# A change to a kernel

A Trainium2 kernel in raw Bass. Each change is traced through the code before it is run; then its result is given, and at the end why.

## The inputs

From the reference program:

~~~python
D_MODEL = 1024
BATCH = 1
SEQ = 512
DEPTH = 1
DEC_BATCH = 1
DEC_SEQ = 64
PAST_LEN = 512
CHUNK = 64
Q_BLOCK = 128
EPS = 1e-6
SSM_HEADS = 16
SSM_HEAD_DIM = 64
SSM_INNER = SSM_HEADS * SSM_HEAD_DIM
SSM_GROUPS = 2
SSM_STATE = 128
CONV_W = 4
CONV_DIM = SSM_INNER + 2 * SSM_GROUPS * SSM_STATE
SB_HEADS = 8
SB_HEAD_DIM = 64
SB_INNER = SB_HEADS * SB_HEAD_DIM
MEM_LEN = 256
MEM_HEADS = 4
MEM_HEAD_DIM = D_MODEL // MEM_HEADS
MOE_GROUPS = 4
EXPERTS_PER_GROUP = 4
N_EXPERTS = MOE_GROUPS * EXPERTS_PER_GROUP
TOP_K_INNER = 2
D_FF_EXPERT = 512
IN_SIZES = (SSM_INNER, CONV_DIM, SSM_HEADS, SB_INNER, SB_INNER, SB_INNER, D_MODEL, D_MODEL)
IN_COLS = sum(IN_SIZES)
kernel_name = "hybrid_ssd_stickbreak_hmoe_stream_step"
~~~

The reference program's inputs, by name, type and shape:

~~~text
x_prompt: float32 [1, 512, 1024]
x_sample: float32 [1, 64, 1024]
cache_sb_k: float32 [1, 1, 512, 8, 64]
cache_sb_v: float32 [1, 1, 512, 8, 64]
state_ssm: float32 [1, 1, 16, 64, 128]
state_conv: float32 [1, 1, 3, 1536]
cache_mem_k: float32 [1, 1, 256, 4, 256]
cache_mem_v: float32 [1, 1, 256, 4, 256]
mem_prompt: float32 [1, 256, 1024]
norm_mix: float32 [1, 1024]
w_in: float32 [1, 1024, 6160]
conv_w: float32 [1, 4, 1536]
conv_b: float32 [1, 1536]
dt_bias: float32 [1, 16]
a_log: float32 [1, 16]
d_skip: float32 [1, 16]
ssm_norm: float32 [1, 1024]
w_ssm_br: float32 [1, 1024, 1024]
w_sb_br: float32 [1, 512, 1024]
w_out: float32 [1, 1024, 1024]
norm_mem_q: float32 [1, 1024]
norm_mem_kv: float32 [1, 1024]
w_mem_q: float32 [1, 1024, 1024]
w_mem_kv: float32 [1, 1024, 2048]
w_mem_o: float32 [1, 1024, 1024]
norm_ffn: float32 [1, 1024]
w_group_router: float32 [1, 1024, 4]
w_expert_router: float32 [1, 1024, 16]
w_gate_e: float32 [1, 16, 1024, 512]
w_up_e: float32 [1, 16, 1024, 512]
w_down_e: float32 [1, 16, 512, 1024]
norm_final: float32 [1024]
~~~

## The kernel

This version passes the check below. Parts that the changes do not touch are left out, as marked.

~~~python
from contextlib import ExitStack
import numpy as np
import concourse.bass as bass
from concourse import mybir
F32 = mybir.dt.float32
F32R = mybir.dt.float32r
U32 = mybir.dt.uint32
BF16 = mybir.dt.bfloat16
ACT = mybir.ActivationFunctionType
ALU = mybir.AluOpType
AX = mybir.AxisListType
P = 128
D = 1024
KD = D // P
LP, LS = 512, 64
T = LP + LS
CH = [(0, 128), (128, 128), (256, 128), (384, 128), (512, 64)]
NC_ = len(CH)
# ... lines 19 to 21 left out
MH, MHD, ML = 4, 256, 256
NE, FF, TOPG, EPG = 16, 512, 4, 4
CONV_C = 12
# ... lines 25 to 30 stand in the diff
WT = 2048
NMRAW, NMHI = 8, 6
NXG = 4
class Arena:
    def __init__(self, nc, words):
        self.nc, self.words, self.at, self.count = nc, words, 0, 0
        self.base = -(-nc.sbuf_base // 32) * 32
        self.offset, self.twin = {}, {}
    def mark(self):
        return self.at
    def back(self, at):
        self.at = at
# ... lines 43 to 51 left out
    def view(self, *shape):
        return shaped(self.flat(int(np.prod(shape))), shape)
    def half(self, *shape):
        return shaped(self.flat((int(np.prod(shape)) + 1) // 2, BF16), shape)
# ... lines 56 to 64 left out
        return bass.AP(tensor=self.twin[name], offset=ap.offset, ap=ap.ap)
# ... lines 66 to 74 left out
def encoder_step(nc, I, O):
    ctx = ExitStack()
    with ctx:
        sem_names = []
        def sem(name):
            assert name not in sem_names
            sem_names.append(name)
            return ctx.enter_context(nc.semaphore(name))
        WORDS = 53200
        A = Arena(nc, WORDS)
        r32 = A.rounded
        ps = ctx.enter_context(nc.psum_tensor("ps", [P, 8 * 512], F32))
        bank = lambda b, n=1: ps[:, b * 512:(b + n) * 512]
        def pair(b, np_=P):
            return bank(b, 2)[:np_].rearrange("p (h n) -> p h n", h=2)[:, :, 0:T // 2]
# ... lines 90 to 102 stand in the diff
        ONES = A.view(P)
        VT = A.view(100)
        CTXT = A.view(36)
# ... lines 106 to 119 left out
        MSLOT = [A.view(WT) for _ in range(6)]
        A.back(ring)
        OSLOT = [A.view(2 * WT) for _ in range(3)]
        base = A.mark()
# ... lines 124 to 126 left out
        spot = A.mark()
# ... lines 128 to 135 left out
        KR = A.view(NC_, 512)
# ... lines 137 to 144 left out
        PKR = A.view(4, 512)
# ... lines 146 to 220 left out
        A.back(late + 2 * KD * ML)
# ... lines 222 to 226 left out
        A.back(late)
        XNR = A.view(NC_, D)
        OT_2 = A.view(KD, P)
        A.back(base)
        MSLOT += [A.view(WT) for _ in range(6)]
        spot = A.mark()
        A.back(NC_ * D)
# ... lines 234 to 240 stand in the diff
        HET = [A.view(4, P) for _ in range(2)]
        IOTA = A.half(P)
        ECAP = A.view(NE)
        W4 = A.view(4)
        TW = A.half(NC_, NE, 5)
# ... lines 246 to 258 stand in the diff
        POSB = A.half(NC_, NE)
        SG, HE = A.view(FF), A.view(FF)
        HETH = [A.view(4, P) for _ in range(2)]
        CNT = A.view(NE)
# ... lines 263 to 268 stand in the diff
        FLAG = A.view(2)
        PC = A.view(NC_)
        TWO = A.half(NC_, 5)
# ... lines 272 to 274 left out
        assert A.at <= late + NC_ * D
# ... lines 276 to 285 left out
        late_stored = sem("late_stored")
# ... lines 287 to 290 left out
        dp_psum = sem("dp_psum")
        ss_ready, rl_ready, ri_ready, xn_ready, tp_psum, ht_ready = (
            sem(n) for n in ("ss_ready", "rl_ready", "ri_ready", "xn_ready", "tp_psum", "ht_ready"))
        N_A, N_G, N_I, N_F = 0, 7, 12, 17
# ... lines 295 to 336 left out
        def split_high(act, n):
# ... lines 338 to 340 left out
            nc.scalar.copy(w_hi(n), tile_view(RAW[n % NRAW], n)).then_inc(wh_ready, 1)
        def split_low(dve, n):
            dve.wait_ge(wh_ready, n + 1)
            raw = tile_view(RAW[n % NRAW], n)
            nc.vector.tensor_tensor(r32(raw), raw, w_hi(n), ALU.subtract).then_inc(wl_ready, 1)
        A_HT, A_YSB, A_ZS, A_MG, A_MT, A_HT2, A_OT = 0, 5, 6, 14, 22, 23, 28
        def act_high(hi, src):
            nc.scalar.copy(r32(hi), src).then_inc(ah_ready, 1)
        def act_low(dve, count, src, hi):
            dve.wait_ge(ah_ready, count)
            nc.vector.tensor_tensor(r32(src), src, r32(hi), ALU.subtract).then_inc(al_ready, 1)
# ... lines 352 to 378 left out
        for first, count, psum, groups in ((W_K, 4, kv_psum, NC_), (W_Q, 2, q_psum, 2), (W_X, 6, xb_psum, 2),
                                           (W_Z, 4, zt_psum, 2), (W_DT, 1, dt_psum, 1), (W_O, 4, wo_psum, NC_),
                                           (W_KV, 8, mkv_psum, 2), (W_MQ, 4, q_psum, 4), (W_MO, 4, mo_psum, NC_)):
# ... lines 382 to 387 left out
        wr_loaded, hn_stored = sem("wr_loaded"), sem("hn_stored")
        lg_psum, route, route_exp, pos_psum, g_ready, g_psum = (
            sem(n) for n in ("lg_psum", "route", "route_exp", "pos_psum", "g_ready", "g_psum"))
        route_const, idx_ready, gains_loaded = sem("route_const"), sem("idx_ready"), sem("gains_loaded")
        mring_loaded = [sem(f"mring_loaded{i}") for i in range(NMRAW)]
        xg_loaded = [sem(f"xg_loaded{i}") for i in range(NXG)]
        y_stored = [sem(f"y_stored{i}") for i in range(2)]
        (gt_psum, gt_ready, ew_used, sg_ready, he_ready, het_psum, het_ready, yo_ready) = (
# ... lines 396 to 402 stand in the diff
        U_ = 10
        OFF = [0, 512, 1024, 896]
        NEVER = -1.0e4
        def keycols(u, kc):
            if u < SBH:
                return OFF[kc], LP - kc * P
            return kc * 256, 256
        def out_dma(eng, dst, src, done=out_stored):
            eng.dma_start(dst, src).then_inc(done, 16)
            if done is out_stored:
                stored[0] += 1
        def norm_stat(i, src, n, scratch):
# ... lines 415 to 417 left out
            nc.scalar.activation(RL[:n, sl], SS[:n, sl], ACT.Ln, scale=1.0 / D, bias=CST[:n, 0:1]).then_inc(rl_ready, 1)
            nc.scalar.wait_ge(rl_ready, i + 1)
            nc.scalar.activation(RI[:n, sl], RL[:n, sl], ACT.Exp, scale=-0.5).then_inc(ri_ready, 1)
        def norm_scale(dve, i, src, n, dst, reused):
            dve.wait_ge(ri_ready, i + 1)
            if reused:
                dve.wait_ge(tp_psum, i - 1)
            nc.vector.tensor_scalar(dst, src, RI[:n, i:i + 1], None, ALU.mult).then_inc(xn_ready, 1)
        def norm_banks(i, b0):
            return bank(b0 + 2 * (i % 2), 2).rearrange("p (c n) -> p c n", c=KD)
        def norm_turn(pe, i, src, n, b0):
            pe.wait_ge(xn_ready, i + 1)
            if i >= 2:
                pe.wait_ge(ht_ready, i - 1)
            for c in range(KD):
                last = nc.tensor.transpose(norm_banks(i, b0)[:, c, 0:n], src[:, c * P:(c + 1) * P], IDENT[:n, :n])
            last.then_inc(tp_psum, 1)
        def norm_gain(dve, i, gain, n, b0, dst):
            dve.wait_ge(tp_psum, i + 1)
            nc.vector.tensor_tensor(dst, norm_banks(i, b0)[:, :, 0:n], bc(gain.unsqueeze(2), [P, KD, n]),
                                    ALU.mult).then_inc(ht_ready, 1)
# ... lines 439 to 445 stand in the diff
        def go(dve, ins):
            route_count[0] += 1
            rstep(dve, route_count[0], ins)
        def router_prepare(dve):
# ... lines 450 to 455 stand in the diff
            assert route_count[0] == route_logits + m - 1
            go(dve, nc.vector.tensor_copy(LG[:n, m, :], bank(3)[:n, 32 * m:32 * m + 20]))
        def one_hot(dve, e, buf):
            nc.vector.tensor_tensor(buf, bc(IOTA.unsqueeze(1), [P, NC_, P]),
                                    bc(POSB[:, :, e:e + 1], [P, NC_, P]), ALU.is_equal).then_inc(g_ready, 1)
        def row_index(dve, e0, e1):
            slots = bank(7)[:, 5 * e0:5 * e1].rearrange("p (e n) -> p e n", n=5)
            go(dve, nc.vector.tensor_copy(TMP2[:, 0, e0:e1], slots[:, :, 0]))
            nc.vector.scalar_tensor_tensor(out=IDX.bitcast(U32)[:, e0:e1], in0=TMP2[:, 0, e0:e1], scalar=float(P),
                                           in1=slots[:, :, 1], op0=ALU.mult, op1=ALU.add).then_inc(idx_ready, 1)
        def route_dve(dve):
            v = nc.vector
            b3 = lambda a: bc(a.unsqueeze(2), [P, NC_, 4])
            g4 = lambda a: a.rearrange("p c (g k) -> p c g k", g=4)
            of_k = lambda a: bc(a.unsqueeze(2), [P, NC_, 4, 4])
# ... lines 471 to 477 stand in the diff
                go(dve, v.tensor_tensor(oh, eq, b3(RF), ALU.is_equal))
            go(dve, v.tensor_reduce(MX, lgg, AX.X, ALU.max))
            go(dve, v.tensor_tensor(EQ, lgg, b3(MX), ALU.is_equal))
            first_largest(EQ, OHG)
            go(dve, v.tensor_tensor(g4(S1), g4(le), of_g(OHG), ALU.mult))
            go(dve, v.tensor_reduce(LSEL, S1.rearrange("p c (g k) -> p c k g", g=4), AX.X, ALU.add))
            go(dve, v.tensor_reduce(MA, LSEL, AX.X, ALU.max))
            go(dve, v.tensor_tensor(EQ, LSEL, b3(MA), ALU.is_equal))
            first_largest(EQ, OH1)
            go(dve, v.scalar_tensor_tensor(out=L2, in0=OH1, scalar=-BIG, in1=LSEL, op0=ALU.mult, op1=ALU.add))
            go(dve, v.tensor_reduce(MB, L2, AX.X, ALU.max))
# ... lines 489 to 496 left out
            dve.wait_ge(hn_stored, 16 * NC_)
            dve.wait_ge(tp_psum, N_I + NC_)
# ... lines 499 to 532 left out
        def gates_out(dve, e0, e1):
# ... lines 534 to 537 left out
            v.tensor_tensor(GATE[:, e0:e1], GATE2[:, e0:e1], slots[:, :, 4], ALU.add).then_inc(idx_ready, 1)
# ... lines 539 to 541 left out
        def group_out(dve, g):
            dve.wait_ge(g_psum, 4 + g)
            row_index(dve, *GROUPS[g])
            gates_out(dve, *GROUPS[g])
        def rows_step(dve):
# ... lines 547 to 549 left out
            go(dve, v.tensor_scalar(POSM, POSM, -1.0, None, ALU.add))
            go(dve, v.tensor_scalar(TMP2, POSP, float(P), None, ALU.is_ge))
            for j in range(2, NC_):
                go(dve, v.scalar_tensor_tensor(out=TMP2, in0=POSP, scalar=float(P * j), in1=TMP2, op0=ALU.is_ge, op1=ALU.add))
            go(dve, v.scalar_tensor_tensor(out=POSP, in0=TMP2, scalar=float((NE - 1) * P), in1=POSP, op0=ALU.mult, op1=ALU.add))
            go(dve, v.tensor_tensor(POSP, POSP, bc(ECAP.unsqueeze(1), [P, NC_, NE]), ALU.add))
# ... lines 556 to 562 stand in the diff
            t0, n = CH[m]
            if m == 0:
                pe.wait_ge(wr_loaded, 96)
            if m:
                pe.wait_ge(route, route_logits + m - 1)
            pe.wait_ge(ht_ready, N_I + m + 1)
            for k in range(KD):
                last = nc.tensor.matmul(bank(3)[:n, 32 * m:32 * m + 20], HT[:, k, t0:t0 + n], WR[:, k, :],
                                        start=(k == 0), stop=(k == KD - 1))
            last.then_inc(lg_psum, 1)
        def slot_rows(pe, e, buf, c0, c1):
            for c in range(NC_):
                last = nc.tensor.matmul(bank(7)[:, 5 * e + c0:5 * e + c1], buf[0:CH[c][1], c, :],
                                        TW[0:CH[c][1], c, e, c0:c1], start=(c == 0), stop=(c == NC_ - 1))
            return last
        def route_pe(pe):
            router_scores(pe, NC_ - 1)
            pe.wait_ge(route, route_mask)
            for c in range(NC_ + 1):
                for c2 in range(min(c + 1, NC_)):
                    n = CH[c2][1]
                    last = nc.tensor.matmul(bank(7)[:, 128 + 16 * c:144 + 16 * c], (TSTR_B if c2 == c else ONES_B)[0:n, :],
                                            MK[0:n, c2, :], start=(c2 == 0), stop=(c2 == min(c, NC_ - 1)))
            last.then_inc(pos_psum, 1)
            pe.wait_ge(g_ready, 1)
            slot_rows(pe, 0, GM[0], 0, 2).then_inc(g_psum, 1)
            pe.wait_ge(g_ready, 3)
            slot_rows(pe, 1, GM[1], 0, 2)
            slot_rows(pe, 2, GM[2], 0, 2).then_inc(g_psum, 1)
            pe.wait_ge(idx_ready, 2)
        def route_gates(pe):
            pe.wait_ge(route, route_steps["gates"])
            for e in range(3):
# ... lines 596 to 606 stand in the diff
            w = I[name][0, e].rearrange("(p k) f -> p k f", p=P)
            nk = w.shape[1] // 2
            first_half[name, e] = len(E_TILES)
            for h in range(2):
                E_TILES.append(w[:, h * nk:(h + 1) * nk, :])
# ... lines 612 to 628 left out
        def expert_high(act, t):
# ... lines 630 to 634 left out
            nc.scalar.copy(e_hi(t), e_raw(t)).then_inc(wh_ready, 1)
        def expert_low(dve, t):
# ... lines 637 to 639 left out
            nc.vector.tensor_tensor(e_lo(t), e_raw(t), e_hi(t), ALU.subtract).then_inc(wl_ready, 1)
# ... lines 641 to 645 left out
        def experts_sp(sp):
            sp.wait_ge(mo_psum, 1)
            sp.wait_ge(late_stored, 16 * 4)
            sp.dma_start(GF, I["norm_ffn"].to_broadcast([P, D])).then_inc(gains_loaded, 16)
            for m, (t0, n) in enumerate(CH):
                sp.wait_ge(xn_ready, N_I + m + 1)
                sp.dma_start(hn_rows[t0:t0 + n, :], XNR[:n, m, :]).then_inc(hn_stored, 16)
            sp.wait_ge(mo_psum, 4 * NC_)
            for t in range(NT):
                if t == 4:
                    sp.wait_ge(ht_ready, N_I + NC_)
                    sp.wait_ge(xg_loaded[0], 16)
                if t >= NMRAW:
                    sp.wait_ge(ew_used, t - NMRAW + 1)
                sp.dma_start(e_raw(t), E_TILES[t]).then_inc(mring_loaded[t % NMRAW], 16)
                if t == 20:
                    sp.dma_start(NF, I["norm_final"].rearrange("(a d) -> a d", a=1).to_broadcast([P, D])).then_inc(gains_loaded, 16)
        def turn_tokens(src):
            rows = src.rearrange("t (p k) -> t k p", k=KD)
# ... lines 665 to 671 left out
        def turn_hidden(he):
            rows = he.rearrange("t (p k) -> t k p", k=4)
# ... lines 674 to 699 left out
        def experts_pe(pe):
            def turn(e):
                pe.wait_ge(xg_loaded[e % NXG], 16 * (e // NXG + 1))
                if e:
                    pe.wait_ge(al_ready, a_tokens(e - 1))
                turn_tokens(XG[e % NXG]).then_inc(gt_psum, 1)
            def rows(name, e, b, h):
# ... lines 707 to 711 left out
            for e in range(NE):
# ... lines 713 to 718 left out
                if e + 1 < NE:
                    pe.wait_ge(al_ready, a_tokens(e + 1))
                    pe.wait_ge(sg_ready, e + 1)
                    rows("w_gate_e", e + 1, 2, 0)
# ... lines 723 to 727 left out
                turn_hidden(HE).then_inc(het_psum, 1)
                if e + 1 < NE:
                    rows("w_gate_e", e + 1, 2, 1)
# ... lines 731 to 740 stand in the diff
                if e:
                    act.wait_ge(he_ready, e)
                nc.scalar.activation(SG, bank(2), ACT.Silu).then_inc(sg_ready, 1)
# ... lines 744 to 752 left out
            for e in range(NE):
# ... lines 754 to 763 left out
                if e + 1 < NE:
                    silu(e + 1)
# ... lines 766 to 782 stand in the diff
                                        ALU.subtract).then_inc(al_ready, 1)
            for t in range(4):
# ... lines 785 to 788 left out
            for e in range(NE):
                t = 6 + 6 * e
                if e + 1 < NE:
# ... lines 792 to 797 stand in the diff
                dve.wait_ge(ew_used, used("w_up_e", e))
                if e:
                    dve.wait_ge(het_psum, e)
                nc.vector.tensor_tensor(HE, bank(3), SG, ALU.mult).then_inc(he_ready, 1)
                dve.wait_ge(ah_ready, a_hidden(e))
                nc.vector.tensor_tensor(r32(HET[e % 2]), bank(4).rearrange("p (c n) -> p c n", c=4), r32(HETH[e % 2]),
                                        ALU.subtract).then_inc(al_ready, 1)
# ... lines 805 to 807 left out
                if e < len(GROUPS):
                    group_one_hots(dve, e)
                for i in range(1, 5):
# ... lines 811 to 816 stand in the diff
                    pool.wait_ge(idx_ready, e + 1)
                for g, (e0, _) in enumerate(GROUPS):
                    if e == e0:
                        pool.wait_ge(idx_ready, 4 + 2 * g)
                if e >= NXG:
                    pool.wait_ge(gt_psum, e - NXG + 1)
# ... lines 823 to 836 stand in the diff
            return OSLOT[i].rearrange("p (k f) -> p k f", f=FF if i < 2 else D)
# ... lines 838 to 844 stand in the diff
        def overflow_pool(e, j):
            nc.gpsimd.wait_ge(idx_ready, 14 + nth(e, j, 4))
            nc.gpsimd.indirect_dma_start(XG[0], None, hn_rows, bass.IndirectOffsetOnAxis(ap=IDXO.bitcast(U32), axis=0)
# ... lines 848 to 853 stand in the diff
                last = pe.matmul(bank(7)[:, 0:5], GM[0][0:n, c, :], TWO[0:n, c, :], start=(c == 0), stop=(c == NC_ - 1))
            last.then_inc(g_psum, 1)
            pe.wait_ge(xg_loaded[0], 16 * (NE // NXG) + nth(e, j, 16))
            turn_tokens(XG[0]).then_inc(gt_psum, 1)
            pe.wait_ge(gt_ready, nth(e, j))
# ... lines 859 to 861 left out
            pe.wait_ge(he_ready, NE + nth(e, j))
            turn_hidden(HE).then_inc(het_psum, 1)
            pe.wait_ge(het_ready, nth(e, j))
            expert_down(HET[0], oview(2)).then_inc(ew_used, 1)
        def overflow_dve(e, j):
            dve = nc.vector
            dve.tensor_scalar(PC.unsqueeze(2), POSM[:, :, bass.ds(e, 1)], -float(P * j), None, ALU.add).then_inc(g_ready, 1)
            dve.tensor_copy(TWO.unsqueeze(2), TW[:, :, bass.ds(e, 1), :]).then_inc(g_ready, 1)
            dve.wait_ge(g_ready, NE + nth(e, j, 3) - 1)
            dve.tensor_tensor(GM[0], bc(IOTA.unsqueeze(1), [P, NC_, P]), bc(PC.unsqueeze(2), [P, NC_, P]),
                              ALU.is_equal).then_inc(g_ready, 1)
            dve.wait_ge(g_psum, 8 + nth(e, j))
            dve.tensor_copy(SLOTO, bank(7)[:, 0:5]).then_inc(idx_ready, 1)
            dve.wait_ge(idx_ready, 11 + nth(e, j, 4))
            dve.tensor_tensor(GATEO[:, 0:1], SLOTO[:, 2:3], SLOTO[:, 3:4], ALU.add).then_inc(idx_ready, 1)
            dve.wait_ge(idx_ready, 12 + nth(e, j, 4))
            dve.tensor_tensor(GATEO[:, 1:2], GATEO[:, 0:1], SLOTO[:, 4:5], ALU.add).then_inc(idx_ready, 1)
            dve.scalar_tensor_tensor(out=IDXO.bitcast(U32), in0=SLOTO[:, 0:1], scalar=float(P), in1=SLOTO[:, 1:2],
                                     op0=ALU.mult, op1=ALU.add).then_inc(idx_ready, 1)
            dve.wait_ge(gt_psum, NE + nth(e, j))
            dve.tensor_copy(GT[0], bank(0, 2).rearrange("p (c n) -> p c n", c=KD)).then_inc(gt_ready, 1)
            dve.wait_ge(sg_ready, NE + nth(e, j))
            dve.wait_ge(ew_used, ew(e, j, 1))
            dve.tensor_tensor(HE, bank(3), SG, ALU.mult).then_inc(he_ready, 1)
            dve.wait_ge(het_psum, NE + nth(e, j))
            dve.tensor_copy(HET[0], bank(4).rearrange("p (c n) -> p c n", c=4)).then_inc(het_ready, 1)
        def overflow_act(e, j):
            act = nc.scalar
            act.wait_ge(ew_used, ew(e, j, 0))
            act.activation(SG, bank(2), ACT.Silu).then_inc(sg_ready, 1)
            act.wait_ge(ew_used, ew(e, j, 2))
# ... lines 893 to 943 stand in the diff
            act.wait_ge(route, route_exps)
            nc.scalar.activation(E4, E4, ACT.Exp).then_inc(route_exp, 1)
# ... lines 946 to 953 stand in the diff
                norm_stat(N_F + m, X[:n, m, :], n, SQ2)
# ... lines 955 to 961 stand in the diff
                dve.wait_ge(ri_ready, N_F + m + 1)
# ... lines 963 to 979 stand in the diff
        def _(sp):
            xr = I["x_prompt"][0].rearrange("(m p) d -> p m d", p=P)
            def load_rows(dst):
                for m in range(4):
                    sp.dma_start(dst[:, m, :], xr[:, m, :]).then_inc(x_loaded[m], 16)
                sp.dma_start(dst[:LS, 4, :], I["x_sample"][0]).then_inc(x_loaded[4], 16)
            def load(n):
                if n >= NRAW:
                    sp.wait_ge(*retire[n - NRAW])
                for k0, src in tiles[n][0]:
                    sp.dma_start(tile_view(RAW[n % NRAW], n)[:, k0:k0 + src.shape[1], :], src).then_inc(ring_loaded[n % NRAW], 16)
# ... lines 991 to 993 left out
            for m in range(2):
                sp.dma_start(MR[:, m, :], I["mem_prompt"][0, m * P:(m + 1) * P, :]).then_inc(mem_loaded[m], 16)
            load(2)
            load(3)
            sp.dma_start(PVR, I["cache_sb_v"][0, 0].rearrange("(c p) h d -> p c (h d)", p=P)).then_inc(past_loaded, 16)
            sp.wait_ge(xn_ready, 7)
            sp.dma_start(PKR, I["cache_sb_k"][0, 0].rearrange("(c p) h d -> p c (h d)", p=P)).then_inc(past_loaded, 16)
            for n in range(4, W_X + 4):
                load(n)
            sp.wait_ge(ysb_ready, 5)
            sp.wait_ge(out_stored, 16 * KV_STORES)
# ... lines 1005 to 1008 left out
            sp.wait_ge(gb_psum, KD)
            load_rows(X)
            for n in range(W_O + 2, W_KV + 5):
                load(n)
            sp.wait_ge(mg_ready, KD)
            sp.wait_ge(wo_psum, 4 * NC_)
            sp.dma_start(MC[:, 0], I["cache_mem_k"][0, 0].rearrange("(m p) h d -> p m (h d)", p=P)).then_inc(memc_loaded, 16)
            sp.dma_start(MC[:, 1], I["cache_mem_v"][0, 0].rearrange("(m p) h d -> p m (h d)", p=P)).then_inc(memc_loaded, 16)
            for n in range(W_KV + 5, len(tiles)):
# ... lines 1018 to 1024 stand in the diff
                nc.gpsimd.memset(m, 0.0).then_inc(const0, 1)
            for m in (TSUF, TINC, TSTR):
# ... lines 1027 to 1030 left out
            for m, op, step, cm in ((IDENT, ALU.not_equal, -1, 1), (TSUF, ALU.is_ge, -1, 1),
                                    (TINC, ALU.is_ge, 1, -1), (TSTR, ALU.is_gt, 1, -1)):
                pool.affine_select(out=m, in_=m, compare_op=op, fill=1.0 if m is IDENT else 0.0, base=0,
                                   pattern=[[step, P]], channel_multiplier=cm).then_inc(consts, 1)
            pool.dma_start(CTXR[0:36, :], I["state_conv"][0, 0].rearrange("j (c p) -> (j c) p", p=P)).then_inc(wr_loaded, 16)
            for i, name in enumerate(("dt_bias", "a_log", "d_skip")):
# ... lines 1037 to 1056 left out
            for i in range(U_ + 1):
                if i < U_:
                    mask(i)
                if i >= 1:
                    pool.wait_ge(sp_raw, i)
                    nc.gpsimd.tensor_copy(r32(LBH[(i - 1) % 2]), LB[(i - 1) % 2]).then_inc(lh_ready, 1)
# ... lines 1063 to 1073 left out
            for g in range(2):
                nc.gpsimd.tensor_tensor(DD[g], bc(IDENT.unsqueeze(1), [P, 4, P]),
                                        bc(DP[:, 4 * g:4 * g + 4].unsqueeze(2), [P, 4, P]), ALU.mult).then_inc(dd_ready, 1)
            for v in range(10):
# ... lines 1078 to 1081 left out
                nc.gpsimd.tensor_tensor(CE[v % 2], CE[v % 2], bc(XC[:, 10 + g, c * P:(c + 1) * P].unsqueeze(1), [P, 8, P]),
                                        ALU.mult).then_inc(ce_ready, 1)
# ... lines 1084 to 1086 left out
            for t in range(4):
                pool.wait_ge(mkv_rows, 4 * (t + 1))
                name = ("mem_k_prompt", "mem_v_prompt")[t // 2]
                dst = O[name][0, 0].rearrange("(m p) h d -> p m (h d)", p=P)[:, :, 512 * (t % 2):512 * (t % 2) + 512]
                out_dma(pool, dst, MKV[:, :, 512 * t:512 * (t + 1)], late_stored)
            moe_pool(pool)
        def mem_out(act, h):
            for dc in range(2):
                act.wait_ge(ot_psum, 2 * h + dc + 1)
                nc.scalar.copy(OT[:, 2 * h + dc, :], bank(4 + 2 * dc, 2)[:, 0:T]).then_inc(ot_ready, 1)
                act.wait_ge(ot_ready, 2 * h + dc + 1)
                act_high(OTH[:, 2 * h + dc, :], OT[:, 2 * h + dc, :])
        def act_ht(i):
            t0, n = CH[i]
            nc.scalar.wait_ge(ht_ready, i + 1)
# ... lines 1102 to 1107 left out
        def _(act):
# ... lines 1109 to 1126 left out
            for i in range(20):
# ... lines 1128 to 1130 left out
                nc.scalar.copy((KR, VR)[t // 2][:n, m, 256 * (t % 2):256 * (t % 2) + 256], bank(4 + i % 4)[:n, 0:256]).then_inc(kv_rows, 1)
# ... lines 1132 to 1139 left out
            def softplus_log(u):
# ... lines 1141 to 1146 left out
                nc.scalar.activation(lb, lb, ACT.Exp, scale=-1.0).then_inc(z_exp, 1)
# ... lines 1148 to 1242 left out
            for t in range(8):
# ... lines 1244 to 1251 left out
                if 2 <= t < NC_ + 2:
                    t0, n = CH[t - 2]
# ... lines 1254 to 1286 left out
        def _(dve):
# ... lines 1288 to 1291 left out
            def scale(i):
# ... lines 1293 to 1296 left out
            def tokens_low(m):
                t0, n = CH[m]
# ... lines 1299 to 1527 left out
            def add_rows(psum, done, split):
                for i in range(4 * NC_):
                    t, m = divmod(i, NC_)
                    n = CH[m][1]
                    if psum is wo_psum and t == 0:
                        dve.wait_ge(x_loaded[m], 32)
                    dve.wait_ge(psum, i + 1)
                    xv = X[:n, m, 256 * t:256 * (t + 1)]
                    if m < NC_ - 1:
                        nc.vector.tensor_tensor(xv, xv, bank(i % 4)[:n, 0:256], ALU.add).then_inc(done, 1)
                    else:
                        add_last(dve, xv, i % 4, t + 1, done)
                    if m == NC_ - 1:
                        split_low(dve, split[t])
# ... lines 1542 to 1546 left out
            for t in range(8):
# ... lines 1548 to 1551 left out
                if 1 <= t < NC_ + 1:
                    t0, n = CH[t - 1]
                    norm_gain(dve, N_G + t - 1, G_MQ, n, 4, HT[:, :, t0:t0 + n])
                if 2 <= t < NC_ + 2:
                    t0, n = CH[t - 2]
# ... lines 1557 to 1564 left out
            def pt_out(a):
                h, m = divmod(a, 5)
                t0, n = CH[m]
# ... lines 1568 to 1604 left out
            def ffn_gain(m):
                t0, n = CH[m]
# ... lines 1607 to 1652 left out
        def _(pe):
# ... lines 1654 to 1689 left out
            for b in range(9):
                if b >= 4:
                    pe.wait_ge(kt_ready, b - 3)
                rows = KR[:, b, :] if b < 4 else PKR[:, b - 4, :] if b < 8 else KR[:, 4, :]
# ... lines 1694 to 1950 left out
            def mscores(a):
                h, m = divmod(a, 5)
                t0, n = CH[m]
# ... lines 1954 to 2038 left out
~~~

## The check

Each version is built for the chip and then run in the instruction-level simulator with its race detector on. The run must end, and the outputs must be finite and agree with the reference within bounds. A version can fail by a data race, a semaphore race, a deadlock, NaN or inf, wrong values, a read of memory that it has not written, or a refusal by the build. The simulator fills memory that was never written with NaN and refuses most reads of bytes that still belong to an earlier tile.

## Change 1, to the kernel above

~~~diff
--- before.py
+++ after.py
@@ -25,6 +25,7 @@
 EPS = 1e-6
 TS = NC_ * P
 CAP = NC_ * P
+NS_ = 14
 BIG = 1.0e30
 C_Z, C_X, C_DT, C_Q, C_K, C_V, C_GS, C_GB = 0, 1024, 2560, 2576, 3088, 3600, 4112, 5136
 NRAW, NHI = 4, 2
@@ -90,13 +91,14 @@
         def halves(ap):
             return ap.rearrange("p (h n) -> p h n", h=2)
         hn_rows = nc.dram_tensor("hn_rows", [T, D], F32, kind="Internal").ap()
-        y_rows = nc.dram_tensor("y_rows", [NE * CAP, D], F32, kind="Internal").ap()
+        y_rows = nc.dram_tensor("y_rows", [1 + NE * CAP, D], F32, kind="Internal").ap()
         X = A.view(NC_, D)
         A.back(0)
         HTH, HTH_F, HTH_END = A.guarded(KD, T)
         A.back(NC_ * D)
         HT, HT_F, HT_END = A.guarded(KD, T)
         IDENT = A.view(P)
+        tsuf = A.mark()
         TSUF = A.view(P)
         TINC = A.view(P)
         TSTR = A.view(P)
@@ -234,7 +236,11 @@
         MSLOT += [A.view(WT) for _ in range(2)]
         A.back(spot)
         XG = [A.view(D) for _ in range(NXG)]
-        YG = [MSLOT[i // 2][:, D * (i % 2):D * (i % 2) + D] for i in range(2 * NC_)]
+        A.back(NC_ * D + 2 * WT)
+        GMT = [A.view(T)]
+        A.back(tsuf)
+        GMT.append(A.view(T))
+        A.back(spot + NXG * D)
         GT = [A.view(KD, P) for _ in range(2)]
         GF = GT[0].rearrange("p k n -> p (k n)")
         GTH = [A.view(KD, P) for _ in range(2)]
@@ -246,13 +252,14 @@
         LG = A.view(NC_, 20)
         MX, SM, PSEL, MA, MB, EX, DEN, GA, GB_, RF = (A.view(NC_) for _ in range(10))
         E4, EQ, OHG, LSEL, OH1, L2, OH2 = (A.view(NC_, 4) for _ in range(7))
-        TSTR_B, ONES_B = A.half(P), A.half(P)
+        TSTR_B, ONES_B, IDENT_B = A.half(P), A.half(P), A.half(P)
         MK = A.half(NC_, NE)
         assert A.at <= late
         A.back(late)
         A.view(NC_, D)
         YO = [A.view(D) for _ in range(2)]
         S1, S2 = A.view(NC_, NE), A.view(NC_, NE)
+        YOH, YOL = (XG[1], XG[3]), (XG[2], YO[1])
         A.back(late)
         NF = A.view(D)
         GM = [A.half(NC_, P) for _ in range(3)]
@@ -263,6 +270,7 @@
         TMP, TMP2, DW, POSP, POSM = (A.view(NC_, NE) for _ in range(5))
         R1F, R2F = A.view(NC_), A.view(NC_)
         R12 = A.view(2, NC_)
+        R12O = A.view(2, NC_)
         GATE = A.view(NE)
         GATE2 = A.view(NE)
         IDX = A.view(NE)
@@ -396,7 +404,10 @@
             sem(n) for n in ("gt_psum", "gt_ready", "ew_used", "sg_ready", "he_ready", "het_psum", "het_ready",
                              "yo_ready"))
         fin_loaded = [sem(f"fin_loaded{i}") for i in range(2)]
-        y1_sum, x3_ready, fin_ready = (sem(n) for n in ("y1_sum", "x3_ready", "fin_ready"))
+        sc_psum, x3_ready, fin_ready = (sem(n) for n in ("sc_psum", "x3_ready", "fin_ready"))
+        yol_ready = sem("yol_ready")
+        rows_added = fin_loaded + xg_loaded[1:]
+        ROWS_BASE = [16, 0] + [16 * (NE // NXG)] * 3
         KV_STORES = 4
         MIX_STORES = 8
         stored = [0]
@@ -439,7 +450,7 @@
         srcA = [(XS[:n, m, :], n) for m, (_, n) in enumerate(CH)] + [(MR[:, m, :], P) for m in range(2)]
         dstA = [HT[:, :, t0:t0 + n] for t0, n in CH] + [MT[:, :, m * P:(m + 1) * P] for m in range(2)]
         route_steps, route_count = {}, [0]
-        route_logits, route_mask, route_exps, route_slots = 4, 28, 30, 32
+        route_logits, route_mask, route_exps, route_slots = 5, 29, 31, 33
         def rstep(dve, n, ins):
             ins.then_inc(route, 1)
             dve.wait_ge(route, n)
@@ -450,6 +461,7 @@
             go(dve, nc.vector.memset(LG, 0.0))
             go(dve, nc.vector.tensor_copy(TSTR_B, TSTR))
             go(dve, nc.vector.tensor_copy(ONES_B, ONES))
+            go(dve, nc.vector.tensor_copy(IDENT_B, IDENT))
         def logits_out(dve, m):
             n = CH[m][1]
             dve.wait_ge(lg_psum, m + 1)
@@ -471,7 +483,7 @@
             of_g = lambda a: bc(a.unsqueeze(3), [P, NC_, 4, 4])
             logits_out(dve, NC_ - 1)
             lgg, le = LG[:, :, 0:4], LG[:, :, 4:20]
-            dve.wait_ge(route_const, 4)
+            dve.wait_ge(route_const, 5)
             def first_largest(eq, oh):
                 go(dve, v.tensor_tensor(eq, eq, bc(W4.unsqueeze(1), [P, NC_, 4]), ALU.mult))
                 go(dve, v.tensor_reduce(RF, eq, AX.X, ALU.max))
@@ -556,7 +568,8 @@
             for s_, r, i in ((S1, R1F, 0), (S2, R2F, 1)):
                 go(dve, v.tensor_tensor(TMP, POSP, s_, ALU.mult))
                 go(dve, v.tensor_reduce(r, TMP, AX.X, ALU.add))
-                go(dve, v.tensor_copy(R12[:, i, :].bitcast(U32), r))
+                go(dve, v.scalar_tensor_tensor(out=R12[:, i, :].bitcast(U32), in0=r, scalar=NS_ * P + 0.5, in1=r, op0=ALU.is_lt, op1=ALU.mult))
+                go(dve, v.scalar_tensor_tensor(out=R12O[:, i, :].bitcast(U32), in0=r, scalar=NE * P + 0.5, in1=r, op0=ALU.is_gt, op1=ALU.mult))
             go(dve, v.tensor_reduce(FLAG[:, 0:1], CNT, AX.X, ALU.max))
             v.tensor_copy(FLAG[:, 1:2].bitcast(U32), FLAG[:, 0:1]).then_inc(idx_ready, 1)
         def router_scores(pe, m):
@@ -596,11 +609,58 @@
                 last = slot_rows(pe, e, GM[e], 2, 5)
             last.then_inc(g_psum, 1)
         GROUPS = ((3, 6), (6, 9), (9, 12), (12, 14), (14, 16))
+        ROWS_AT = 3 + 2 * len(GROUPS) + 1
         def route_group(pe, g):
             for e in range(*GROUPS[g]):
                 pe.wait_ge(g_ready, e + 1)
                 last = slot_rows(pe, e, GM[e % 3], 0, 5)
             last.then_inc(g_psum, 1)
+        def turn_one_hots(pe, step):
+            if step == 0:
+                pe.wait_ge(g_ready, NE)
+                pe.wait_ge(idx_ready, ROWS_AT)
+            else:
+                pe.wait_ge(ht_ready, N_F + step)
+            if step < 2:
+                for c in range(4):
+                    last = nc.tensor.matmul(bank(7)[:, c * P:(c + 1) * P], GM[(NS_ + step) % 3][:, c, :], IDENT_B,
+                                            start=True, stop=True)
+            else:
+                for i in range(2):
+                    last = nc.tensor.matmul(bank(7)[:, i * LS:(i + 1) * LS], GM[(NS_ + i) % 3][0:LS, 4, :], IDENT_B[0:LS, 0:LS],
+                                            start=True, stop=True)
+            last.then_inc(tp_psum, 1)
+        def one_hots_out(step):
+            nc.scalar.wait_ge(tp_psum, N_F + step + 1)
+            if step == 0:
+                nc.scalar.wait_ge(fin_loaded[0], 16)
+            if step < 2:
+                nc.scalar.copy(r32(GMT[step][:, 0:LP]), bank(7)).then_inc(ht_ready, 1)
+            else:
+                nc.scalar.copy(r32(GMT[0][:, LP:T]), bank(7)[:, 0:LS]).then_inc(dp_psum, 1)
+                nc.scalar.copy(r32(GMT[1][:, LP:T]), bank(7)[:, LS:2 * LS]).then_inc(ht_ready, 1)
+        SC_BANK = (0, 2, 6, 4, 0)
+        def spread(m, i):
+            t0, n = CH[m]
+            for h in range(2):
+                for y in (YOH[i], YOL[i]):
+                    last = nc.tensor.matmul(bank(SC_BANK[m] + h)[:n, :], r32(GMT[i][:, t0:t0 + n]), r32(y[:, 512 * h:512 * (h + 1)]),
+                                            start=(i == 0 and y is YOH[i]), stop=(i == 1 and y is YOL[i]))
+            return last
+        def spread_pe(pe):
+            pe.wait_ge(ht_ready, N_F + 3)
+            pe.wait_ge(yol_ready, 1)
+            spread(0, 0)
+            spread(1, 0)
+            pe.wait_ge(yo_ready, NE)
+            pe.wait_ge(yol_ready, 2)
+            spread(0, 1).then_inc(sc_psum, 1)
+            spread(1, 1).then_inc(sc_psum, 1)
+            for m in range(2, NC_):
+                if m == NC_ - 1:
+                    pe.wait_ge(x3_ready, 1)
+                spread(m, 0)
+                spread(m, 1).then_inc(sc_psum, 1)
         E_TILES = []
         first_half = {}
         def expert_tiles(name, e):
@@ -731,10 +791,14 @@
                 pe.wait_ge(al_ready, a_hidden(e))
                 if e:
                     pe.wait_ge(yo_ready, e)
+                if e == NS_ + 1:
+                    pe.wait_ge(yol_ready, 1)
                 for h in range(2):
                     half_down(pe, first_half["w_down_e", e] + h, HETH[e % 2], HET[e % 2], h)
                 if e < len(GROUPS):
                     route_group(pe, e)
+                if 0 <= e - 11 < 3:
+                    turn_one_hots(pe, e - 11)
         def experts_act(act):
             def silu(e):
                 act.wait_ge(ew_used, used("w_gate_e", e))
@@ -766,17 +830,28 @@
                 for i in range(3, 6):
                     expert_high(act, t + i)
                 act.wait_ge(ew_used, used("w_down_e", e))
-                if e >= 2:
+                if 2 <= e < NS_:
                     act.wait_ge(y_stored[e % 2], 16 * (e // 2))
                 if e == 0:
                     act.wait_ge(idx_ready, 3)
                 for g, (e0, _) in enumerate(GROUPS):
                     if e == e0:
                         act.wait_ge(idx_ready, 5 + 2 * g)
+                if e >= NS_:
+                    nc.scalar.activation(r32(YOH[e - NS_]), bank(5, 2), ACT.Copy, scale=GATE[:, e:e + 1]).then_inc(yo_ready, 1)
+                    continue
                 nc.scalar.activation(YO[e % 2], bank(5, 2), ACT.Copy, scale=GATE[:, e:e + 1]).then_inc(yo_ready, 1)
+                if 0 <= e - 11 < 3:
+                    one_hots_out(e - 11)
                 act.wait_ge(yo_ready, e + 1)
-                act.dma_start(y_rows[e * P:(e + 1) * P, :], YO[e % 2]).then_inc(y_stored[e % 2], 16)
+                act.dma_start(y_rows[1 + e * P:1 + (e + 1) * P, :], YO[e % 2]).then_inc(y_stored[e % 2], 16)
         def experts_dve(dve):
+            def result_low(i):
+                dve.wait_ge(yo_ready, NS_ + i + 1)
+                if i:
+                    dve.wait_ge(y_stored[1], 16 * (NS_ // 2))
+                nc.vector.scalar_tensor_tensor(out=r32(YOL[i]), in0=bank(5, 2), scalar=GATE[:, NS_ + i:NS_ + i + 1],
+                                               in1=r32(YOH[i]), op0=ALU.mult, op1=ALU.subtract).then_inc(yol_ready, 1)
             def tokens_low(e):
                 dve.wait_ge(ah_ready, a_tokens(e))
                 nc.vector.tensor_tensor(r32(GT[e % 2]), bank(0, 2).rearrange("p (c n) -> p c n", c=KD), r32(GTH[e % 2]),
@@ -792,6 +867,8 @@
                     tokens_low(e + 1)
                 expert_low(dve, t - 1)
                 expert_low(dve, t)
+                if e == NS_ + 1:
+                    result_low(0)
                 if 1 <= e <= len(GROUPS):
                     group_out(dve, e - 1)
                 dve.wait_ge(sg_ready, e + 1)
@@ -811,6 +888,7 @@
                     expert_low(dve, t + i)
                 if e == len(GROUPS) + 1:
                     rows_step(dve)
+            result_low(1)
         def experts_pool(pool):
             for e in range(NE):
                 if e < 2:
@@ -823,14 +901,15 @@
                 pool.indirect_dma_start(XG[e % NXG], None, hn_rows,
                                         bass.IndirectOffsetOnAxis(ap=IDX.bitcast(U32)[:, e:e + 1], axis=0)
                                         ).then_inc(xg_loaded[e % NXG], 16)
-        def overflow(eng, body):
-            eng.wait_ge(idx_ready, 14)
-            count = eng.value_load(FLAG[0:1, 1:2].bitcast(U32), min_val=0, max_val=T)
+        def slots_needed(eng):
+            eng.wait_ge(idx_ready, ROWS_AT)
+            return eng.value_load(FLAG[0:1, 1:2].bitcast(U32), min_val=0, max_val=T)
+        def overflow(eng, body, count):
             with eng.If(count > P):
                 with eng.Fori(0, NE) as e:
                     for j in range(1, NC_):
                         body(e, j)
-                        eng.wait_ge(y_stored[0], 16 * (NE // 2) + nth(e, j, 16))
+                        eng.wait_ge(y_stored[0], 16 * (NS_ // 2) + nth(e, j, 16))
         def nth(e, j, k=1):
             return e * (k * (NC_ - 1)) + k * j
         def oview(i):
@@ -838,7 +917,7 @@
         def ew(e, j, i):
             return NT + nth(e, j, 3) - 2 + i
         def overflow_sp(e):
-            nc.sync.wait_ge(y_stored[0], 16 * (NE // 2) + nth(e, 0, 16))
+            nc.sync.wait_ge(y_stored[0], 16 * (NS_ // 2) + nth(e, 0, 16))
             for i, name in enumerate(("w_gate_e", "w_up_e", "w_down_e")):
                 nc.sync.dma_start(oview(i), I[name][0, bass.ds(e, 1)].rearrange("a (p k) f -> p (a k) f", p=P)
                                   ).then_inc(mring_loaded[0], 16)
@@ -848,6 +927,9 @@
                                          ).then_inc(xg_loaded[0], 16)
         def overflow_pe(e, j):
             pe = nc.tensor
+            pe.wait_ge(yo_ready, NE)
+            pe.wait_ge(yol_ready, 2)
+            pe.wait_ge(ht_ready, N_F + 3)
             pe.wait_ge(g_ready, NE + nth(e, j, 3))
             for c in range(NC_):
                 n = CH[c][1]
@@ -893,51 +975,55 @@
             act.wait_ge(idx_ready, 14 + nth(e, j, 4))
             act.activation(YO[0], bank(5, 2), ACT.Copy, scale=GATEO[:, 1:2]).then_inc(yo_ready, 1)
             act.wait_ge(yo_ready, NE + nth(e, j))
-            act.dma_start(y_rows[bass.ds(e * P + NE * P * j, P), :], YO[0]).then_inc(y_stored[0], 16)
+            act.dma_start(y_rows[bass.ds(1 + e * P + NE * P * j, P), :], YO[0]).then_inc(y_stored[0], 16)
         def moe_sp(sp):
             experts_sp(sp)
             sp.wait_ge(ew_used, NT)
-            sp.wait_ge(idx_ready, 14)
+            sp.wait_ge(idx_ready, ROWS_AT)
             count = sp.value_load(FLAG[0:1, 1:2].bitcast(U32), min_val=0, max_val=T)
             with sp.If(count > P):
                 with sp.Fori(0, NE) as e:
                     overflow_sp(e)
+            for m, (t0, n) in enumerate(CH):
+                sp.wait_ge(fin_ready, m + 1)
+                dst = O["y_prompt"][0, t0:t0 + n, :] if m < 4 else O["y_sample"][0]
+                out_dma(sp, dst, X[:n, m, :], hn_stored)
         def moe_pool(pool):
             pool.wait_ge(mo_psum, 1)
             pool.iota(IOTA, [[1, P]], base=0, channel_multiplier=0, allow_small_or_imprecise_dtypes=True).then_inc(route_const, 1)
-            pool.iota(ECAP, [[P, NE]], base=0, channel_multiplier=0, allow_small_or_imprecise_dtypes=True).then_inc(route_const, 1)
+            pool.iota(ECAP, [[P, NE]], base=1, channel_multiplier=0, allow_small_or_imprecise_dtypes=True).then_inc(route_const, 1)
             for i in range(4):
                 last = pool.memset(W4[:, i:i + 1], float(8 >> i))
             last.then_inc(route_const, 1)
+            pool.memset(TSUF[0:8, :], 0.0).then_inc(route_const, 1)
             for c in range(NC_):
                 pool.memset(TW[:, c, :, 0], float(c))
             pool.iota(TW[:, :, :, 1], [[0, NC_], [0, NE]], base=0, channel_multiplier=1,
                       allow_small_or_imprecise_dtypes=True).then_inc(route_const, 1)
+            pool.wait_ge(route_const, 5)
+            pool.dma_start(y_rows[0:1, :].rearrange("a (p n) -> (a p) n", p=8), TSUF[0:8, :]).then_inc(rows_added[0], 16)
             experts_pool(pool)
+            pool.wait_ge(idx_ready, ROWS_AT)
+            for i in range(2):
+                pool.wait_ge(y_stored[i], 16 * (NS_ // 2))
+            pool.wait_ge(rows_added[0], 16)
+            add_rows(pool, y_rows[0:1 + NS_ * P, :], R12, 0)
+            count = pool.value_load(FLAG[0:1, 1:2].bitcast(U32), min_val=0, max_val=T)
             pool.wait_ge(gt_psum, NE)
-            pool.wait_ge(idx_ready, 14)
-            count = pool.value_load(FLAG[0:1, 1:2].bitcast(U32), min_val=0, max_val=T)
             with pool.If(count > P):
                 for e in range(NE):
                     for j in range(1, NC_):
                         overflow_pool(e, j)
-                        pool.wait_ge(y_stored[0], 16 * (NE // 2) + nth(e, j, 16))
+                        pool.wait_ge(y_stored[0], 16 * (NS_ // 2) + nth(e, j, 16))
+                add_rows(pool, y_rows, R12O, 32)
+        def add_rows(pool, rows, index, done):
             for i in range(2):
-                pool.wait_ge(y_stored[i], 16 * (NE // 2))
-            with pool.If(count > P):
-                gather_results(pool, y_rows)
-            with pool.If(count <= P):
-                gather_results(pool, y_rows[0:NE * P, :])
-            for m, (t0, n) in enumerate(CH):
-                pool.wait_ge(fin_ready, m + 1)
-                dst = O["y_prompt"][0, t0:t0 + n, :] if m < 4 else O["y_sample"][0]
-                out_dma(pool, dst, X[:n, m, :], late_stored)
-        def gather_results(pool, rows):
-            for m, (t0, n) in enumerate(CH):
-                for i in range(2):
-                    pool.indirect_dma_start(YG[2 * m + i][:n, :], None, rows,
-                                            bass.IndirectOffsetOnAxis(ap=R12.bitcast(U32)[:n, i, m:m + 1], axis=0)
-                                            ).then_inc((fin_loaded + xg_loaded[1:])[m], 16)
+                for m, (t0, n) in enumerate(CH):
+                    if i or done:
+                        pool.wait_ge(rows_added[m], ROWS_BASE[m] + done + 16 * i)
+                    pool.indirect_dma_start(X[:n, m, :], None, rows,
+                                            bass.IndirectOffsetOnAxis(ap=index.bitcast(U32)[:n, i, m:m + 1], axis=0),
+                                            compute_op=ALU.add).then_inc(rows_added[m], 16)
         def moe_act(act):
             for t in range(4):
                 expert_high(act, t)
@@ -946,8 +1032,8 @@
             nc.scalar.activation(EX, EX, ACT.Exp).then_inc(route_exp, 1)
             act.wait_ge(idx_ready, 2)
             experts_act(act)
-            act.wait_ge(y_stored[0], 16 * (NE // 2))
-            overflow(act, overflow_act)
+            act.wait_ge(y_stored[0], 16 * (NS_ // 2))
+            overflow(act, overflow_act, slots_needed(act))
             exp_and_ln()
             for m, (_, n) in enumerate(CH):
                 act.wait_ge(x3_ready, m + 1)
@@ -955,7 +1041,11 @@
         def moe_dve(dve):
             route_dve(dve)
             experts_dve(dve)
-            overflow(dve, overflow_dve)
+            count = slots_needed(dve)
+            overflow(dve, overflow_dve, count)
+            with dve.If(count > P):
+                for m in range(NC_):
+                    dve.wait_ge(rows_added[m], ROWS_BASE[m] + 64)
             dve.wait_ge(gains_loaded, 32)
             def finish(m):
                 n = CH[m][1]
@@ -963,17 +1053,17 @@
                 nc.vector.scalar_tensor_tensor(out=X[:n, m, :], in0=X[:n, m, :], scalar=RI[:n, 17 + m:18 + m], in1=NF[:n, :],
                                                op0=ALU.mult, op1=ALU.mult).then_inc(fin_ready, 1)
             for m, (_, n) in enumerate(CH):
-                dve.wait_ge((fin_loaded + xg_loaded[1:])[m], 32 if m < 2 else 16 * (NE // NXG) + 32)
-                nc.vector.tensor_tensor(X[:n, m, :], X[:n, m, :], YG[2 * m][:n, :], ALU.add).then_inc(y1_sum, 1)
-                dve.wait_ge(y1_sum, m + 1)
-                nc.vector.tensor_tensor(X[:n, m, :], X[:n, m, :], YG[2 * m + 1][:n, :], ALU.add).then_inc(x3_ready, 1)
+                dve.wait_ge(rows_added[m], ROWS_BASE[m] + 32)
+                dve.wait_ge(sc_psum, m + 1)
+                nc.vector.tensor_tensor(X[:n, m, :], X[:n, m, :], bank(SC_BANK[m], 2)[:n], ALU.add).then_inc(x3_ready, 1)
                 if m:
                     finish(m - 1)
             finish(NC_ - 1)
         def moe_pe(pe):
             route_pe(pe)
             experts_pe(pe)
-            overflow(pe, overflow_pe)
+            overflow(pe, overflow_pe, slots_needed(pe))
+            spread_pe(pe)
         SQ2 = GT[0].rearrange("p c n -> p (c n)")
         block = ctx.enter_context(nc.Block())
         @block.sync
@@ -1018,7 +1108,7 @@
                 load(n)
             moe_sp(sp)
             sp.wait_ge(out_stored, 16 * MIX_STORES)
-            sp.wait_ge(late_stored, 16 * (4 + NC_))
+            sp.wait_ge(hn_stored, 16 * 2 * NC_)
         @block.gpsimd
         def _(pool):
             for m in (IDENT, ):
~~~

### Trace

1. Hunks in order.
- NS_ = 14; y_rows gains a row 0.
- GMT[0] sits at word 9216, GMT[1] at TSUF; YG is gone.
- IDENT_B is added; YOH = XG[1], XG[3]; YOL = XG[2], YO[1]; R12O is added.
- Semaphores: sc_psum and yol_ready are added. rows_added = fin_loaded[0], fin_loaded[1], xg_loaded[1..3], with bases 16, 0, 64, 64, 64.
- Route constants rise by 1; route_const goes to 5; ROWS_AT is 14.
- R12/R12O use masked indices.
- turn_one_hots and one_hots_out use bank 7; spread uses bank pairs 0, 2, 6, 4, 0.
- Experts 14 and 15 stay in SBUF; their stores are removed.
- Overflow gets new waits and row offset 1.
- Pool adds rows into X by accumulating indirect DMA; outputs move to SP on hn_stored.
- DVE adds the PSUM result to X.

2. Space. Late area: NF 1024, GM 960, POSB 40, SG and HE 1024, HETH 1024, CNT 16, five arrays 400, small ones about 100. That is about 4.6K words of 5120, so R12O's 10 words fit. The total up to `assert A.at <= late` has left-out terms. GMT[0] covers 9216..9792 while HT data ends no earlier than 9728; the guard size is left out, so overlap with IDENT cannot be shown. GMT[1] covers TSUF, TINC, TSTR, ONES and 64 words of VT. TSTR and ONES are copied to bf16 forms for later use, and no later printed line reads the fp32 originals.

3. Indices. ECAP starts at 1. Expert 13, position 127 gives 1+1664+127 = 1792, below 1792.5, so it is kept. Expert 14 starts at 1793 and maps to row 0. Expert 15, position 127 gives 2048, below the overflow threshold 2048.5. The first gather view has 1793 rows. Row 0 is written from `TSUF[0:8, :]`, eight rows of 128, and Pool waits `rows_added[0], 16`. All rows in that view are written.

4. One-hot turning. Experts 14 and 15 occupy GM[2] and GM[0], exactly `(NS_ + step) % 3`. At e=11 PE waits g_ready 16 and idx_ready 14; all bank 7 slots have been read by then, since the last group count is 13 and rows_step adds 14. Act waits tp_psum 18, copies, and raises ht_ready to 18; PE step 1 waits for 18. Step 2 waits for 19, and Act ends at 20. Each transposing matmul has K tokens and M=128 slots, and its output [slot, token] is the right lhsT for spread. Start flags on disjoint finished columns lose no sum.

5. Does the TSUF DMA race with GMT[1]? Act waits fin_loaded[0] at 16 in step 0 before writing GMT[1] in step 1. Later additions to fin_loaded[0] require the expert-13 store, issued after that Act wait. This one is ordered.

6. Results 14 and 15. Act writes YOH[0] in XG[1] after down(14); turn(13) finished long before. DVE at e=15 waits yo_ready 15, reads banks 5 and 6, and raises yol_ready to 1; PE waits for that before down(15). Does the new wait make a cycle? DVE needs Act's activation 14, which needs down(14), whose hidden low came in DVE trip 14. No part needs down(15). YOL[1]=YO[1] waits y_stored[1] at 112: stores 1, 3, ..., 13 are seven. YO[0] likewise has seven, e=0..12.

7. Spread. Pairs 0 and 2 were last read for tokens, SG and HE, which down(15) depends on. Pair 6 follows yol_ready 2 and ht_ready 20. The second use of pair 0 waits `x3_ready, 1`. The Trainium skill's PSUM page says a group start clears bits over its bank; each of the open groups has separate banks, so the i=1 matmuls accumulate. High and low parts are both written through r32. Operands are in SBUF and the 512-column outputs fill one bank each.

8. DMA into X. The second addition to each chunk waits `ROWS_BASE[m] + 16`, and DVE waits base+32. The overflow additions start at base+32 and DVE waits base+64. X's earlier writer is ordered through idx_ready. Data order on X closes. SP output increments reach 80+80 = 160, matching its last wait.

9. Semaphore reuse. The removed order had `pool.wait_ge(gt_psum, NE)` before all result gathers; add_rows now precedes it. Its first round waits for nothing per chunk: `if i or done:` is false for i=0, done=0. Chunk 4 adds 16 to xg_loaded[3], the semaphore of token gathers 3, 7, 11 and 15. PE's `turn(15)` waits `xg_loaded[3], 64`, meant for gather 15. Do Pool's other waits imply that this wait has passed?

10. idx_ready 14 comes from DVE trip 6. The y_stored waits reach the stores of experts 12 and 13, hence down(13) on PE. So everything depends on whether PE passes turn(15) before down(13). The loop placement of turn is left out. The printed structure has trip e wait `a_tokens(e + 1)` before gate(e+1), so turn(14) precedes down(13); this orders chunk 3's xg_loaded[2], and chunk 2's xg_loaded[1] is also complete. For 15 the printed requirement is only that turn(15) precede gate(15) in trip 14, after down(13). The five unprinted lines after `def rows` must hold its body, turn(0) and any initial gate rows, leaving little room for running two experts ahead. With turn(e+1) in trip e, nothing printed orders it before the addition.

11. With that placement, gathers 3, 7 and 11 supply 48. Gather 15 can be in flight when the chunk-4 accumulation is issued. The DMA page of the Trainium skill warns that two DMAs in flight sharing one semaphore can satisfy a wait before the first has landed: engine increments from the accumulation can fill missing increments of gather 15. PE may then read XG[3] early. Even when timing usually lands gather 15 first, no wait establishes the order. fin_loaded and xg_loaded[1], [2] do not have this gap.

12. Weighing. Indices, banks, new SBUF aliases and waits on yo_ready/yol_ready hold up. The HT guard and the first space assertion remain unseen. The earliest supported fault is the moved gt_psum 16 wait: xg_loaded[3] can receive chunk 4's increments while turn(15)'s wait for 64 is still open. A semaphore race is forecast, with the left-out turn placement as the main uncertainty.

Verdict before the run: it fails with a semaphore race (chance of passing: 36 in 100).

### Result

The version failed with a semaphore race.

~~~text
SemaphoreRace: Pool (I-960) increments semaphore 239:xg_loaded3 from 64 to 80 and is not ordered after PE (I-12715)'s wait for it >= 64, which can be met by Pool (I-941) (incremented it to 64) and also by this update: on hardware the wait may pass after either.
~~~

## Trying a fix

Steps 9 to 11 found this fault: Pool's I-960, the first chunk 4 addition, takes `xg_loaded3` from 64 to 80 unordered against PE I-12715's wait for 64, likely in `turn(15)`. The repair must put all token turns before `add_rows`; the moved `gt_psum` wait supplies that.

~~~diff
--- before.py
+++ after.py
@@ -1008,7 +1008,7 @@
                 pool.wait_ge(y_stored[i], 16 * (NS_ // 2))
             pool.wait_ge(rows_added[0], 16)
+            pool.wait_ge(gt_psum, NE)
             add_rows(pool, y_rows[0:1 + NS_ * P, :], R12, 0)
             count = pool.value_load(FLAG[0:1, 1:2].bitcast(U32), min_val=0, max_val=T)
-            pool.wait_ge(gt_psum, NE)
             with pool.If(count > P):
                 for e in range(NE):
~~~

The sixteenth `gt_psum` increment follows PE's wait on `xg_loaded[3]`, so every addition now follows all token turns. No deadlock is expected: gather 15 is issued before the moved wait, and the turns need no row addition. Counts and space stay the same. The remaining risk is a later fault that the race hid, in the spread, the accumulating DMA or the final output. Chance of passing: 77 in 100.

The patched version passed the check.

The pass confirms that the moved `gt_psum` wait cures the race in the check; the patched version was not run on a chip. The patch holds back the whole first round until `turn(15)` is done, but the repair did not have to put all turns before `add_rows`: only the chunk 4 addition lacked an order. A wait of Pool for `xg_loaded[3]` to reach 64 before that addition would also give one, though it was not run. "all token turns" is too wide: `overflow_pe` turns tokens after that round, counted on `xg_loaded[0]`, outside `rows_added`. No printed place needs the same mend. Whether the inputs of the check reach the overflow branch is not printed, so the pass alone does not prove the overflow additions.

## Why change 1 failed

An increment that a wait did not count is safe when it is ordered after the wait, or after the increments that the wait counted. Pool had waited for neither `turn(15)` nor the landing of gather 15. The starting kernel protected these lines by waiting for `gt_psum` 16 before its result gathers.

By the Trainium skill's DMA page a chip could be harmed: early engine increments of the addition can stand in for missing ones of gather 15, and PE would read stale `XG[3]`. No wait forbade it.

The trace in hindsight. The forecast was right, and by the real cause. Steps 9 to 11 decided it and hold.

Step 10 rested on left-out lines and a guess about where `turn` is called; the message bears out that no order reached the wait. In the printed code only `turn(15)` makes PE wait for `xg_loaded[3]` to reach 64. Step 2 left open the guard of HT and the space under the first assertion. The patched version keeps that layout and passes the check, so neither stops the build or the simulator. No second fault showed.

To carry over. When an increment reuses a semaphore on which an earlier wait may still be open, check that it is ordered either after that wait or after the increments that the wait counts. Waits on other results, such as stores of earlier experts, supply that order only if those results themselves come after that wait or those increments.
